# A change to a kernel

A Trainium2 kernel in raw Bass. Each change is traced through the code before it is run; then its result is given, and at the end why.

## The inputs

From the reference program:

~~~python
D_MODEL = 2048
BATCH = 1
SEQ = 256
DEPTH = 1
ATT_HEAD_DIM = 128
ATT_HEADS = D_MODEL // ATT_HEAD_DIM
ATT_KV_HEADS = ATT_HEADS // 4
ATT_GROUP = ATT_HEADS // ATT_KV_HEADS
WINDOW = 128
BLOCK = 128
ROPE_THETA = 10000.0
RWKV_HEAD_DIM = 64
RWKV_HEADS = D_MODEL // RWKV_HEAD_DIM
RWKV_DIM = RWKV_HEADS * RWKV_HEAD_DIM
DECAY_LORA = max(32, int(round(1.8 * D_MODEL ** 0.5 / 32)) * 32)
ICLR_LORA = max(32, int(round(1.8 * D_MODEL ** 0.5 / 32)) * 32)
GATE_LORA = max(32, int(round(0.6 * D_MODEL ** 0.8 / 32)) * 32)
D_FF = 4 * D_MODEL
NORM_EPS = 1e-6
GN_EPS = 64e-5
MASK_VALUE = -1e30
Q_COLS = ATT_HEADS * ATT_HEAD_DIM
KV_COLS = ATT_KV_HEADS * ATT_HEAD_DIM
SHIFT_SIZES = [RWKV_DIM, RWKV_DIM, RWKV_DIM, DECAY_LORA, DECAY_LORA, ICLR_LORA, ICLR_LORA, GATE_LORA]
SHIFT_COLS = sum(SHIFT_SIZES)
IN_SIZES = [Q_COLS, KV_COLS, KV_COLS, SHIFT_COLS, D_MODEL, D_MODEL]
IN_COLS = sum(IN_SIZES)
kernel_name = 'hybrid_swa_rwkv7_sandwich_block'
def setup_inputs(seed: int = 0) -> dict:
    key = jax.random.key(seed)
    ks = jax.random.split(key, 26)
    f32 = jnp.float32
    nrm = lambda k, shape, scale: scale * jax.random.normal(k, shape, f32)
    gain = lambda k: 1.0 + 0.05 * jax.random.normal(k, (DEPTH, D_MODEL), f32)
    return {
        'x': jax.random.normal(ks[0], (BATCH, SEQ, D_MODEL), f32),
        'norm_pre_mix': gain(ks[1]),
        'w_in': nrm(ks[2], (DEPTH, D_MODEL, IN_COLS), D_MODEL ** -0.5),
        'mu_shift': jax.random.uniform(ks[3], (DEPTH, SHIFT_COLS), f32),
        'attn_sink': nrm(ks[4], (DEPTH, ATT_HEADS), 0.5),
        'w0_fwd': jax.random.uniform(ks[5], (DEPTH, RWKV_DIM), f32, -4.0, 0.5),
        'w_up_fwd': nrm(ks[6], (DEPTH, DECAY_LORA, RWKV_DIM), 0.1),
        'w0_bwd': jax.random.uniform(ks[7], (DEPTH, RWKV_DIM), f32, -4.0, 0.5),
        'w_up_bwd': nrm(ks[8], (DEPTH, DECAY_LORA, RWKV_DIM), 0.1),
        'a0_fwd': nrm(ks[9], (DEPTH, RWKV_DIM), 0.1),
        'a_up_fwd': nrm(ks[10], (DEPTH, ICLR_LORA, RWKV_DIM), 0.1),
        'a0_bwd': nrm(ks[11], (DEPTH, RWKV_DIM), 0.1),
        'a_up_bwd': nrm(ks[12], (DEPTH, ICLR_LORA, RWKV_DIM), 0.1),
        'g_up': nrm(ks[13], (DEPTH, GATE_LORA, RWKV_DIM), GATE_LORA ** -0.5),
        'k_k': 0.85 + nrm(ks[14], (DEPTH, RWKV_DIM), 0.05),
        'k_a': 1.0 + nrm(ks[15], (DEPTH, RWKV_DIM), 0.05),
        'r_k': nrm(ks[16], (DEPTH, RWKV_DIM), 0.1),
        'ln_x_gain': gain(ks[17]),
        'ln_x_bias': nrm(ks[18], (DEPTH, RWKV_DIM), 0.01),
        'w_out': nrm(ks[19], (DEPTH, D_MODEL, D_MODEL), D_MODEL ** -0.5),
        'norm_post_mix': gain(ks[20]),
        'norm_pre_ffn': gain(ks[21]),
        'w_ffn_up': nrm(ks[22], (DEPTH, D_MODEL, D_FF), D_MODEL ** -0.5),
        'w_ffn_down': nrm(ks[23], (DEPTH, D_FF, D_MODEL), D_FF ** -0.5),
        'norm_post_ffn': gain(ks[24]),
    }
def setup_inputs(seed=0):
    import zlib
    import numpy as np
    out = dict(_drawn_inputs(seed))
    spreads = {}
    factors = {'attn_sink': 8.0, 'a0_fwd': 2.713, 'a0_bwd': 2.847, 'k_k': 3.049, 'ln_x_bias': 8.0}
    for name, (base, spread) in spreads.items():
        noise = np.random.default_rng([zlib.crc32(name.encode()), seed]).standard_normal(out[name].shape)
        drawn = base * np.exp(spread * noise) if base else spread * noise
        out[name] = __import__('jax').numpy.asarray(drawn.astype(out[name].dtype))
    for name, factor in factors.items():
        out[name] = (out[name] * factor).astype(out[name].dtype)
    return out
~~~

## The kernel

This version passes the check below. Parts that the changes do not touch are left out, as marked.

~~~python
from contextlib import ExitStack
import numpy as np
import concourse.bass as bass
from concourse import mybir
D = 2048
T = 256
P = 128
KT = D // P
HD = 128
KVH = 4
GRP = 4
PAIRS = D // P
# ... lines 13 to 26 left out
C_ID, C_GM, C_CENT, C_HALF, C_SEL = 0, 128, 640, 768, 896
# ... lines 28 to 33 left out
    def __init__(self, sem, per=1, base=0):
        self.sem, self.per, self.base = sem, per, base
    def n(self, count):
        return self.base + count
# ... lines 38 to 75 left out
def block_kernel(nc, I, cst_d, csa_d, lm_d, out_d):
# ... lines 77 to 80 left out
    with ctx:
# ... lines 82 to 94 left out
        small = sb("small", [P, 64])
        cells = sb("cells", [P, 8])
        epsh = sb("epsh", [P, 4])
        diag = sb("diag", [P, 2, P])
        ident = cst[:, C_ID:C_ID + P]
        centred, ones_half, hsel = cst[:, C_CENT:C_CENT + P], cst[:, C_HALF:C_HALF + P], cst[:, C_SEL:C_SEL + 2]
        PB = [ctx.enter_context(nc.psum_tensor(f"bank{b}", [P, 512], f32)) for b in range(8)]
# ... lines 102 to 111 left out
        xtok = sb("xtok", [P, 2, D], stack=att)
# ... lines 113 to 177 left out
        acc = sb("acc", [P, 2, D], stack=ffn)
        hres = sb("hres", [P, 2, D], stack=ffn)
# ... lines 180 to 190 left out
        for name, per in dict(
            ld_x=1, ld_c=1, ld_c2=1, ld_p=1, n_sq=8, n_st=2, n_pow=1, x_n=2, x_tp=1, x_hi=1, x_lo=1, prm_ms=1,
# ... lines 193 to 202 left out
            mg_hi=1, mg_lo=1, mg_last=1, x_free=1, part=1, p_ev=1, p_add=1, o_pl=1, o_cp=1, ld_h=1, ld_g=1, m_h=1,
            h_sc=1, h_tp=1, h_hi=1, h_lo=1, up_re=8, up_sq=8, up_hi=8, up_lo=8, dn_acc=4, f_g=1, f_last=1, f_o=1, ld_g2=1, done=1,
# ... lines 205 to 212 left out
        U_OUT = U_RW + 4 * PAIRS
        U_FF = U_OUT + 16
# ... lines 215 to 232 left out
        def kept(b, n):
            return acc[:, b, 512 * n:512 * n + 512]
        block = ctx.enter_context(nc.Block())
        @block.sync
        def _(sp):
            def load(u_static, u_count, src, n=P, style="B"):
# ... lines 239 to 245 left out
                sp.dma_start(dst, src).then_inc(raw_full[slot].sem, 16)
# ... lines 247 to 250 left out
            for b in range(2):
                sp.dma_start(xtok[:, b, :], I["x"][0][P * b:P * b + P, :]).then_inc(s["ld_x"].sem, 16)
# ... lines 253 to 314 left out
            with sp.Fori(0, FCH, 1) as i:
                for j in range(8):
                    load(U_FF + j, 16 * i + U_FF + j, w_up[:, bass.ds(P * j + 1024 * i, P)].rearrange("(k p) c -> p k c", p=P))
                for j in range(8):
                    nblk, kc = j // 2, j % 2
                    load(U_FF + 8 + j, 16 * i + U_FF + 8 + j,
                         w_dn[bass.ds(512 * kc + 1024 * i, 512), 512 * nblk:512 * nblk + 512].rearrange("(k p) c -> p k c", p=P), style="A")
            sp.wait_ge(s["m_h"].sem, s["m_h"].n(8))
            sp.dma_start(gain[:], I["norm_post_ffn"].partition_broadcast(P)[:, 0, :]).then_inc(s["ld_g2"].sem, 16)
            for b in range(2):
                for half in range(2):
                    sp.wait_ge(s["f_o"].sem, s["f_o"].n(2 * b + half + 1))
                    hs = slice(1024 * half, 1024 * half + 1024)
                    sp.dma_start(out_d[0][b * P:(b + 1) * P, hs], acc[:, b, hs]).then_inc(s["done"].sem, 16)
            sp.wait_ge(s["done"].sem, s["done"].n(64))
        @block.scalar
        def _(act):
# ... lines 332 to 347 left out
            for b in range(2):
                for q in range(4):
                    c = 4 * b + q
                    A.activation(squares_out[:, 512 * c:512 * c + 512], xtok[:, b, 512 * q:512 * q + 512], ACT.Square,
                                 accum_out=small[:, c:c + 1]).then_inc(s["n_sq"].sem, 1)
            def hi_parts(turned, hi, banks, col, k0=0, k1=KT):
                for k in range(k0, k1):
                    act.wait_ge(s[turned].sem, k // 2 + 1)
                    A.activation(xT[:, k, 0, :], banks[(k // 2) % 4][:, T * (k % 2):T * (k % 2) + T], ACT.Copy,
# ... lines 357 to 419 left out
            hi_parts("x_tp", "x_hi", PB[2:6], 80, 0, 8)
            cut_attention(1)
            hi_parts("x_tp", "x_hi", PB[2:6], 80, 8, KT)
# ... lines 423 to 596 left out
                             bias=pB[:, bass.ds(64 + i, 1)]).then_inc(s["y2"].sem, 1)
            for j in range(3):
                dense(j, 0)
                cut_pair(j, 0)
            squares(0)
            dense(3, 0)
            cut_pair(3, 0)
            key_parts(0)
            for j in range(6):
                low_rank(j)
                if j == 2:
                    decays(0)
                    decays_exp(0)
            dense(0, 1)
            act.wait_ge(s["vtp"].sem, s["vtp"].at(0))
            A.activation(Vt[:].rearrange("p a b -> p (a b)"), PB[2][:, T:2 * T], ACT.Copy).then_inc(s["vts"].sem, 1)
            cut_pair(0, 1)
            gate_up(0)
            dense(1, 1)
            cut_pair(1, 1)
            plain(0, 0)
            with act.Fori(0, PAIRS - 2, 1) as i:
                pair(i, i + 1, i + 1, i + 2)
            pair(PAIRS - 2, PAIRS - 1, PAIRS - 1, PAIRS)
            pair(PAIRS - 1, None, PAIRS, PAIRS + 1)
            cut_hi(U_OUT + 8, U_OUT + 8)
            act.wait_ge(s["y5"].sem, s["y5"].n(16))
            merged_hi(15, 16)
            act.dma_start(gain[:], I["norm_post_mix"].partition_broadcast(P)[:, 0, :]).then_inc(s["ld_g"].sem, 16)
            act.dma_start(hres[:], I["x"][0].rearrange("(b p) c -> p b c", p=P)).then_inc(s["ld_h"].sem, 16)
            cut_hi(U_OUT + 9, U_OUT + 9)
            for b in range(2):
                keep_part(1, b)
            for u in range(U_OUT + 10, U_OUT + 14):
                cut_hi(u, u)
            def squares_of(n):
                for b in range(2):
                    if n < 2:
                        act.wait_ge(s["p_add"].sem, s["p_add"].n(2 * n + b + 1))
                        src = kept(b, n)
                    else:
                        act.wait_ge(w_used.sem, w_used.n(U_OUT + 13 + n))
                        src = out_banks(n, 3)[b][:, :]
                    A.activation(junk[:, 2 * n + b, :], src, ACT.Square, accum_out=small[:, 16 + 4 * b + n:17 + 4 * b + n])\
                        .then_inc(s["n_sq"].sem, 1)
            for n in range(3):
                cut_hi(U_OUT + 14 + n, U_OUT + 14 + n)
                squares_of(n)
            squares_of(3)
            cut_hi(U_FF + 1, U_FF + 1)
            def sumsq(src, norm, b, q, scale=1.0):
                col = 16 * norm + 4 * b + q
# ... lines 649 to 656 stand in the diff
                slot = u_static % 4
                act.wait_ge(raw_full[slot].sem, raw_full[slot].n(raw_count(u_static) + (u - u_static) * 4))
                act.wait_ge(w_used.sem, w_used.n(u - 1))
                A.activation(whi[:, u_static % 2, 0:1024], raw[:, slot, 0:1024], ACT.Copy).then_inc(w_hi.sem, 1)
            def chunk(i, last):
                for j in range(16):
                    u = U_FF + j
                    if j < 8:
                        act.wait_ge(w_used.sem, w_used.n(16 * i + u + 1))
                        act.wait_ge(s["up_sq"].sem, s["up_sq"].at(i, j - 1) if j else s["up_sq"].before(i))
                        A.activation(fa[:, j % 2, :], PB[u % 2][:, 0:T], ACT.Relu).then_inc(s["up_re"].sem, 1)
                    if not (last and j >= 14):
                        cut_first(u + 2, 16 * i + u + 2)
                    if j < 8:
                        act.wait_ge(s["up_sq"].sem, s["up_sq"].at(i, j + 1))
                        A.activation(ft[:, j, 0, :], fs[:, j % 2, :], ACT.Copy).then_inc(s["up_hi"].sem, 1)
                    if not (last and j >= 14):
                        cut_hi(u + 2, 16 * i + u + 2, 1)
                    if last and j < 8:
                        act.wait_ge(s["m_h"].sem, s["m_h"].n(8))
                        act.wait_ge(s["n_sq"].sem, s["n_sq"].before(2))
                        sumsq(hres, 2, j // 4, j % 4)
                    if last and j in (11, 13, 15):
                        n = (j - 11) // 2
                        act.wait_ge(s["dn_acc"].sem, s["dn_acc"].at(i, n + 1))
                        for b in range(2):
                            sumsq_last(b, n)
            with act.Fori(0, FCH - 1, 1) as i:
                chunk(i, False)
            chunk(FCH - 1, True)
            for b in range(2):
                act.wait_ge(s["f_last"].sem, s["f_last"].n(b + 1))
                sumsq_last(b, 3)
        @block.vector
        def _(dve):
            V = nc.vector
            def cut_lo(u_static, u, half=None):
                dve.wait_ge(w_hi.sem, w_hi.n(2 * u + (1 if half == 0 else 2)))
                part = {None: slice(0, 2048), 0: slice(0, 1024), 1: slice(1024, 2048)}[half]
                x = V.tensor_tensor(wlo[:, u_static % 2, part], raw[:, u_static % 4, part], whi[:, u_static % 2, part].bitcast(f32),
                                    ALU.subtract)
                if half != 0:
                    x.then_inc(w_lo.sem, 1)
            def rstd(col, norm, eps=EPS):
                dve.wait_ge(s["n_sq"].sem, s["n_sq"].at(norm))
                V.tensor_reduce(small[:, col + 8:col + 10], small[:, col:col + 8].rearrange("p (b q) -> p b q", b=2), AX.X, ALU.add)\
                    .then_inc(s["n_st"].sem, 1)
                dve.wait_ge(s["n_st"].sem, s["n_st"].at(norm, 1))
                V.tensor_scalar(small[:, col + 10:col + 12], small[:, col + 8:col + 10], 1.0 / D, eps, ALU.mult, ALU.add)\
                    .then_inc(s["n_st"].sem, 1)
            V.memset(prow[:], 0.0).then_inc(s["prm_ms"].sem, 1)
            V.memset(epsh[:], -0.5).then_inc(s["exp_ms"].sem, 1)
# ... lines 709 to 714 left out
            def diagonals(norm, col, name):
                dve.wait_ge(s["n_pow"].sem, s["n_pow"].at(norm))
                for b in range(2):
                    V.tensor_scalar(diag[:, b, :], ident, small[:, col + 12 + b:col + 13 + b], None, ALU.mult).then_inc(s[name].sem, 1)
            def lo_parts(hi, lo, banks, col, k0=0, k1=KT):
                for k in range(k0, k1):
                    if k % 2 == 0:
                        dve.wait_ge(s[hi].sem, k + 2)
                    V.scalar_tensor_tensor(xT[:, k, 1, :], banks[(k // 2) % 4][:, T * (k % 2):T * (k % 2) + T], pB[:, col + k:col + k + 1],
                                           xT[:, k, 0, :].bitcast(f32), ALU.mult, ALU.subtract).then_inc(s[lo].sem, 1)
            diagonals(0, 0, "x_n")
            cut_lo(0, 0)
            lo_parts("x_hi", "x_lo", PB[2:6], 80, 0, 8)
            cut_lo(1, 1)
            lo_parts("x_hi", "x_lo", PB[2:6], 80, 8, KT)
# ... lines 730 to 839 left out
            class Prep:
# ... lines 841 to 868 left out
                def products(self, d):
                    w = self.w
                    w("decs", d + 1)
                    for tb in range(2):
                        src = dec[d][:, P * tb:P * tb + P]
                        if d == 0:
                            x = V.tensor_tensor_scan(Pd[0][:, tb, 1:P + 1], src, zero[:], P0SCALE, ALU.mult, ALU.add)
                        else:
                            x = V.tensor_tensor_scan(Pd[1][:, tb, 0:P][:, ::-1], src[:, ::-1], zero[:], P0SCALE, ALU.mult, ALU.add)
# ... lines 878 to 1097 left out
                cut_lo(u, u)
            def add_part(n):
                dve.wait_ge(w_used.sem, w_used.n(U_OUT + 13 + n))
                dve.wait_ge(s["p_ev"].sem, s["p_ev"].n(2 * n + 2))
                for b in range(2):
                    V.tensor_tensor(kept(b, n), kept(b, n), out_banks(n, 3)[b][:, :], ALU.add).then_inc(s["p_add"].sem, 1)
            def scaled(n):
                for b in range(2):
                    dve.wait_ge(s["n_sq"].sem, s["n_sq"].n(8 + 2 * n + b + 1))
                    x = V.tensor_tensor(kept(b, n), out_banks(n, 3)[b][:, :], gain[:, 512 * n:512 * n + 512], ALU.mult)
                x.then_inc(s["o_cp"].sem, 1)
            dve.wait_ge(s["ld_g"].sem, s["ld_g"].n(16))
            for n in range(2):
                add_part(n)
                cut_lo(U_OUT + 14 + n, U_OUT + 14 + n)
            cut_lo(U_FF, U_FF)
            scaled(2)
            scaled(3)
            rstd(16, 1, 4 * EPS)
            dve.wait_ge(s["n_pow"].sem, s["n_pow"].at(1))
            dve.wait_ge(s["ld_h"].sem, s["ld_h"].n(16))
            dve.wait_ge(s["o_cp"].sem, s["o_cp"].n(2))
            dve.wait_ge(s["o_pl"].sem, s["o_pl"].n(4))
            for q in range(4):
                for b in range(2):
                    hs = slice(512 * q, 512 * q + 512)
                    V.scalar_tensor_tensor(hres[:, b, hs], acc[:, b, hs], small[:, 28 + b:29 + b], hres[:, b, hs], ALU.mult, ALU.add)\
                        .then_inc(s["m_h"].sem, 1)
            lo_parts("h_hi", "h_lo", PB[4:8], 96, 0, 8)
            cut_lo(U_FF + 1, U_FF + 1)
            lo_parts("h_hi", "h_lo", PB[4:8], 96, 8, KT)
            def chunk(i, last, first=False):
                for j in range(16):
                    u = U_FF + j
                    if j < 8:
                        dve.wait_ge(s["up_re"].sem, s["up_re"].at(i, j + 1))
                        V.tensor_tensor(fs[:, j % 2, :], fa[:, j % 2, :], fa[:, j % 2, :], ALU.mult).then_inc(s["up_sq"].sem, 1)
                    if not (last and j >= 14):
                        dve.wait_ge(w_hi.sem, w_hi.n(2 * (16 * i + u) + 5))
                        V.tensor_tensor(wlo[:, u % 2, 0:1024], raw[:, (u + 2) % 4, 0:1024], whi[:, u % 2, 0:1024].bitcast(f32), ALU.subtract)
                    if j < 8:
                        dve.wait_ge(s["up_sq"].sem, s["up_sq"].at(i, j + 1))
                        dve.wait_ge(s["up_hi"].sem, s["up_hi"].at(i, j + 1))
                        V.tensor_tensor(ft[:, j, 1, :], fs[:, j % 2, :], ft[:, j, 0, :].bitcast(f32), ALU.subtract).then_inc(s["up_lo"].sem, 1)
                    if not (last and j >= 14):
                        dve.wait_ge(w_hi.sem, w_hi.n(2 * (16 * i + u) + 6))
                        V.tensor_tensor(wlo[:, u % 2, 1024:], raw[:, (u + 2) % 4, 1024:], whi[:, u % 2, 1024:].bitcast(f32), ALU.subtract)\
                            .then_inc(w_lo.sem, 1)
                    if j % 2 == 1 and j > 8:
                        n = (j - 9) // 2
                        if last and n == 0:
# ... lines 1149 to 1154 stand in the diff
                            if first:
                                x = V.tensor_copy(kept(b, n), bank)
                            else:
                                x = V.tensor_tensor(kept(b, n), kept(b, n), bank, ALU.add)
                            if last and n == 3:
                                x.then_inc(s["f_last"].sem, 1)
                        if not (last and n == 3):
                            x.then_inc(s["dn_acc"].sem, 1)
            chunk(0, False, True)
            with dve.Fori(0, FCH - 2, 1) as i:
                chunk(i + 1, False)
            chunk(FCH - 1, True)
            dve.wait_ge(s["ld_g2"].sem, s["ld_g2"].n(16))
            for b in range(2):
                dve.wait_ge(s["f_last"].sem, s["f_last"].n(b + 1))
                x = V.tensor_tensor(fin[:, b, :], kept(b, 3), gain[:, 1536:], ALU.mult)
# ... lines 1171 to 1179 stand in the diff
            for b in range(2):
                finished(acc[:, b, 0:1024], acc[:, b, 0:1024], b, 0, 1024).then_inc(s["f_o"].sem, 1)
                finished(acc[:, b, 1024:1536], acc[:, b, 1024:1536], b, 1024, 1536)
                finished(acc[:, b, 1536:], fin[:, b, :], b, 1536, D).then_inc(s["f_o"].sem, 1)
        @block.gpsimd
        def _(pool):
            Gp = nc.gpsimd
            def power(norm, col):
                pool.wait_ge(s["n_st"].sem, s["n_st"].at(norm))
                Gp.tensor_tensor(small[:, col + 12:col + 14], small[:, col + 10:col + 12], epsh[:, 0:2], ALU.pow).then_inc(s["n_pow"].sem, 1)
            pool.wait_ge(s["exp_ms"].sem, s["exp_ms"].n(1))
            power(0, 0)
            pool.wait_ge(s["ld_c2"].sem, s["ld_c2"].n(32))
            Gp.memset(raw4[:], 0.0).then_inc(s["zr"].sem, 1)
            Gp.memset(lact[:], 0.0).then_inc(s["zr"].sem, 1)
            Gp.memset(zero[:], 0.0).then_inc(s["zr"].sem, 1)
            Gp.memset(Pd[0][:, :, 0:1], P0SCALE).then_inc(s["zr"].sem, 1)
            Gp.memset(Pd[1][:, :, P:P + 1], P0SCALE).then_inc(s["zr"].sem, 1)
            pool.wait_ge(s["prm_ev"].sem, s["prm_ev"].n(3))
            Gp.tensor_scalar(der[:, 0:64], pA[:, 48:112], 0.5, None, ALU.mult).then_inc(s["drv"].sem, 1)
            Gp.tensor_scalar(der[:, 64:80], pB[:, 16:32], 0.5, None, ALU.mult).then_inc(s["drv"].sem, 1)
            Gp.tensor_scalar(der[:, 80:96], pB[:, 16:32], -0.5, 1.0, ALU.mult, ALU.add).then_inc(s["drv"].sem, 1)
            Gp.tensor_scalar(der[:, 96:112], pB[:, 0:16], -1.0, None, ALU.mult).then_inc(s["drv"].sem, 1)
            pool.wait_ge(s["x_tp"].sem, s["x_tp"].n(8))
            for d in range(2):
                Gp.memset(G[:, :, d, :, :], 0.0).then_inc(s["zr"].sem, 1)
            pool.wait_ge(s["ld_c"].sem, s["ld_c"].n(16))
            pool.wait_ge(s["zr"].sem, s["zr"].n(7))
            for d in range(2):
                Gp.tensor_copy(G[:, 0, d, :, :], ident.unsqueeze(1).to_broadcast([P, 4, P])).then_inc(s["drv"].sem, 1)
            blocks = lambda t: t.rearrange("p (a b) -> p a b", a=2)
            def prep(n):
                w = lambda name, k=None: pool.wait_ge(s[name].sem, s[name].at(n, k))
                w("ssm")
                Gp.tensor_tensor(st[:, 4:8], st[:, 0:4], epsh[:, 0:4], ALU.pow).then_inc(s["rs"].sem, 1)
                incl = (Pd[0][:, :, 1:P + 1], Pd[1][:, :, 0:P])
                excl = (Pd[0][:, :, 0:P], Pd[1][:, :, 1:P + 1])
                pool.wait_ge(s["asc"].sem, s["asc"].before(n))
                for d in range(2):
                    w("scan", d + 1)
                    Gp.tensor_tensor(blocks(AR[d][:, 1, :]), blocks(sh[:, 0, :]), incl[d], ALU.mult)
                w("nkk")
                for d in range(2):
                    Gp.tensor_tensor(blocks(AR[d][:, 0, :]), blocks(kk[:]), excl[d], ALU.mult).then_inc(s["ar"].sem, 1)
                w("km2", 2)
                w("ss")
                Gp.tensor_tensor(nb[:, 1, :], km[0][:], km[1][:], ALU.add).then_inc(s["kbs"].sem, 1)
                w("kbs")
                w("rkd")
                Gp.tensor_tensor(rk[:], rk[:], nb[:, 1, :], ALU.mult).then_inc(s["t2"].sem, 1)
            def merged_lo(g, k0, k1):
                pool.wait_ge(s["mg_hi"].sem, s["mg_hi"].n(g + 1))
# ... lines 1232 to 1265 left out
                if isinstance(i, int) and i == PAIRS - 2:
                    merged_lo(2, 8, 12)
                w("vars")
                Gp.tensor_tensor(st[:, 4:8], st[:, 0:4], epsh[:, 0:4], ALU.pow).then_inc(s["vpow"].sem, 1)
            prep(0)
            with pool.Fori(0, PAIRS - 2, 1) as i:
                pair(i, i + 1)
            pair(PAIRS - 2, PAIRS - 1)
            pair(PAIRS - 1, None)
            pool.wait_ge(s["ld_g"].sem, s["ld_g"].n(16))
            for n in range(2):
                for b in range(2):
                    pool.wait_ge(s["n_sq"].sem, s["n_sq"].n(8 + 2 * n + b + 1))
                    Gp.tensor_tensor(kept(b, n), kept(b, n), gain[:, 512 * n:512 * n + 512], ALU.mult).then_inc(s["o_pl"].sem, 1)
            power(1, 16)
            pool.wait_ge(s["ld_g2"].sem, s["ld_g2"].n(16))
            for n in range(3):
                for b in range(2):
                    pool.wait_ge(s["n_sq"].sem, s["n_sq"].n(24 + 2 * n + b + 1))
                    Gp.tensor_tensor(kept(b, n), kept(b, n), gain[:, 512 * n:512 * n + 512], ALU.mult).then_inc(s["f_g"].sem, 1)
            power(3, 48)
        @block.tensor
        def _(pe):
            M = nc.tensor.matmul
            def unit_b(u_static, u, k0=0, k1=KT):
                if k0 == 0:
                    pe.wait_ge(w_lo.sem, w_lo.n(u + 1))
                bank = PB[u_static % 2]
                hi, lo = whi[:, u_static % 2, :], wlo[:, u_static % 2, :]
                for k in range(k0, k1):
                    h, l = hi[:, P * k:P * k + P], lo[:, P * k:P * k + P]
                    M(bank[:, 0:T], h, xT[:, k, 0, :], start=k == 0, stop=False)
                    M(bank[:, 0:T], h, xT[:, k, 1, :], start=False, stop=False)
                    x = M(bank[:, 0:T], l, xT[:, k, 0, :], start=False, stop=k == KT - 1)
                if k1 == KT:
                    x.then_inc(w_used.sem, 1)
            def unit_a(u_static, u, act_tiles, banks, first, last, done=None):
                pe.wait_ge(w_lo.sem, w_lo.n(u + 1))
                hi, lo = whi[:, u_static % 2, :], wlo[:, u_static % 2, :]
                for k in range(4):
                    t = act_tiles[k]
                    for b in range(2):
                        ah, al = t[:, 0, P * b:P * b + P], t[:, 1, P * b:P * b + P]
                        wh, wl = hi[:, 512 * k:512 * k + 512], lo[:, 512 * k:512 * k + 512]
                        f, e = first and k == 0, last and k == 3
                        M(banks[b][:, :], ah, wh, start=f, stop=False)
                        M(banks[b][:, :], ah, wl, start=False, stop=False)
                        x = M(banks[b][:, :], al, wh, start=False, stop=e)
                x.then_inc(w_used.sem, 1)
                return x
            pe.wait_ge(s["ld_c"].sem, s["ld_c"].n(16))
# ... lines 1317 to 1323 stand in the diff
                    if k2 >= 4:
                        pe.wait_ge(s[free].sem, 2 * (k2 - 3))
# ... lines 1326 to 1332 stand in the diff
                        products(k2 - 3)
                for k2 in range(5, 8):
                    products(k2)
            def scores(g, h):
                pe.wait_ge(s["k_r"].sem, s["k_r"].at(g))
                pe.wait_ge(s["q_r"].sem, s["q_r"].at(g, h + 1))
                pe.wait_ge(s["sc_m"].sem, s["sc_m"].at(g, h - 1) if h >= 2 else s["sc_m"].before(g))
                for qb in range(2):
                    x = M(PB[3 + h % 2][:, T * qb:T * qb + T], qr[:, h % 2, P * qb:P * qb + P], kr[:], start=True, stop=True)
                x.then_inc(s["sc"].sem, 1)
            def turn(g, h):
                pe.wait_ge(s["prn"].sem, s["prn"].at(g, h + 1))
                pe.wait_ge(s["p_T"].sem, s["p_T"].at(g, h) if h else s["p_T"].before(g))
                for sbk in range(2):
                    for qb in range(2):
                        x = nc.tensor.transpose(PB[5][:, T * sbk + P * qb:T * sbk + P * qb + P], prb[:, h % 2, qb, P * sbk:P * sbk + P], ident)
                x.then_inc(s["p_tp"].sem, 1)
            def weigh(g, h):
                pe.wait_ge(s["p_T"].sem, s["p_T"].at(g, h + 1))
                pe.wait_ge(s["v_tok"].sem, s["v_tok"].at(g))
                pe.wait_ge(s["o_ev"].sem, s["o_ev"].at(g, h) if h else s["o_ev"].before(g))
                for sbk in range(2):
                    x = M(PB[6][:, 0:T], vtok[:, sbk, :], prT[:, sbk, :], start=sbk == 0, stop=sbk == 1)
                x.then_inc(s["pv"].sem, 1)
            def step(j, g, hg, u_static, i=0):
                u = u_static + 6 * i
                if u_static >= 2:
                    pe.wait_ge(d_evac.sem, d_evac.n(u - 1))
                h = (j + 1) % 6
                if hg is not None and h < 4:
                    unit_b(u_static, u, 0, 4)
                    weigh(hg, h)
                    unit_b(u_static, u, 4, 8)
                else:
                    unit_b(u_static, u, 0, 8)
                if j == 2 and g is not None:
                    pe.wait_ge(d_evac.sem, d_evac.n(u))
                    for tb in range(2):
                        x = nc.tensor.transpose(PB[2][:, P * tb:P * tb + P], vf[:, P * tb:P * tb + P], ident)
                    x.then_inc(s["v_tp"].sem, 1)
                h = (j + 3) % 6
                if hg is not None and h < 4:
                    scores(hg, h)
                unit_b(u_static, u, 8, KT)
# ... lines 1377 to 1383 stand in the diff
                for j in (3, 4, 5):
                    step(j, i, i, j, i)
                for j in (0, 1, 2):
                    step(j, i + 1, i, 6 + j, i)
            for j in (3, 4, 5):
                step(j, KVH - 1, KVH - 1, 18 + j)
            for j in (0, 1, 2):
                step(j, None, KVH - 1, U_GA + j)
            pe.wait_ge(d_evac.sem, d_evac.n(U_GA + 2))
            unit_b(U_GA + 3, U_GA + 3)
            with pe.Fori(0, 3, 1) as i:
                for j in range(4):
                    pe.wait_ge(d_evac.sem, d_evac.n(4 * i + 4 + U_GA + j - 1))
                    unit_b(U_GA + j, 4 * i + 4 + U_GA + j)
            def low_rank(j):
                pe.wait_ge(d_evac.sem, d_evac.n(U_LO + j - 1))
                unit_b(U_LO + j, U_LO + j)
            def out_part(j, k0=0, k1=KT):
                u, (n, kc), banks = U_OUT + j, OUT[j], out_banks(*OUT[j])
                hi, lo = whi[:, u % 2, :], wlo[:, u % 2, :]
                if k0 == 0:
                    pe.wait_ge(w_lo.sem, w_lo.n(u + 1))
                    if kc < 3:
                        pe.wait_ge(s["mg_lo"].sem, s["mg_lo"].n(kc + 1))
                    else:
                        pe.wait_ge(s["mg_lo"].sem, s["mg_lo"].n(4))
                        pe.wait_ge(s["mg_last"].sem, s["mg_last"].n(1))
                for c in range((k0 + 1) // 2, (k1 + 1) // 2):
                    b, k = c // 4, c % 4
                    if k == 0 and j == 0:
                        pe.wait_ge(d_evac.sem, d_evac.n(U_OUT - 1 + b))
                    elif k == 0 and j in (3, 12):
                        pe.wait_ge(s["p_ev"].sem, s["p_ev"].n((1 if j == 3 else 3) + b))
                    t, dst = xT[:, 4 * kc + k, :, P * b:P * b + P], banks[b][:, :]
                    wh, wl = hi[:, 512 * k:512 * k + 512], lo[:, 512 * k:512 * k + 512]
                    fresh = k == 0 and (kc == 0 or n < 2 and kc == 3)
                    ends = k == 3 and (kc == 3 or n < 2 and kc == 2)
                    M(dst, t[:, 0, :], wh, start=fresh, stop=False)
                    M(dst, t[:, 0, :], wl, start=False, stop=False)
                    x = M(dst, t[:, 1, :], wh, start=False, stop=ends)
                    if c == 3 and n < 2 and kc == 2:
                        x.then_inc(s["part"].sem, 1)
                if k1 == KT:
                    x.then_inc(w_used.sem, 1)
            def dense(j, n, k0=0, k1=KT):
                if isinstance(n, int) and n >= PAIRS:
                    out_part(4 * (n - PAIRS) + j, k0, k1)
                    return
                u_static, u = pair_unit(j, n)
                if k0 == 0:
                    pe.wait_ge(d_evac.sem, d_evac.n(u - 1))
# ... lines 1435 to 1437 left out
                for k in range(k0, k1):
                    M(bank[:, :], hi[:, P * k:P * k + P], xT[:, k, :, :], start=k == 0, stop=False)
                    x = M(bank[:, 0:T], lo[:, P * k:P * k + P], xT[:, k, 0, :], start=False, stop=k == KT - 1)
# ... lines 1441 to 1445 left out
            class Prep:
# ... lines 1447 to 1449 left out
                def lora_w(self):
                    n = self.n
                    pe.wait_ge(s["up_ld"].sem, s["up_ld"].n(16 * 5 * n + 80))
                    for q in range(2):
                        x = M(PB[2][:, T * q:T * q + T], upw[0:DL, q, :], lact[0:DL, q, :], start=True, stop=True)
                    inc(x, "lw")
                def lora_a(self):
                    for q in range(2):
                        x = M(PB[3][:, T * q:T * q + T], upw[0:DL, 2 + q, :], lact[0:DL, 2 + q, :], start=True, stop=True)
                    inc(x, "la")
                def squares(self):
                    self.w("sqd")
                    for tb in range(2):
                        x = M(PB[7][:, 2 * tb:2 * tb + 2], sq[:, P * tb:P * tb + P], hsel, start=True, stop=True)
                    inc(x, "ss")
                def norms(self):
                    self.w("rrep")
                    for tb in range(2):
                        x = M(PB[7][:, P * tb:P * tb + P], rep[:, tb, :], ident, start=True, stop=True)
                    inc(x, "rbc")
            class Gram:
# ... lines 1471 to 1473 left out
                def values(self):
                    self.w("shifted")
                    self.w("tws")
                    for tb in range(2):
                        x = M(PB[2][:, T + P * tb:T + P * tb + P], sh[:, 2, P * tb:P * tb + P], centred, start=True, stop=True)
                    inc(x, "vtp")
                def gate(self):
                    self.w("vts")
                    for q in range(2):
                        x = M(PB[2][:, 0:T], upg[:, q, :], gact[:, q, :], start=q == 0, stop=q == 1)
                    inc(x, "lg")
                def heads(self, g):
# ... lines 1486 to 1500 left out
                    for a, src in enumerate((bh[d], kh[d])):
                        for h in range(2):
                            hp = slice(64 * h, 64 * h + 64)
                            x = M(PB[3 + 2 * d + h][:, T * a:T * a + T], src[hp, ts], AR[d][hp, :, ts], start=True, stop=True)
                    inc(x, "gram")
                def bonus(self):
# ... lines 1507 to 1509 left out
                    x = M(PB[7][:, T:2 * T], ones_half, rk[:], start=True, stop=True)
                    inc(x, "bonm")
            def pair(i, n, d1, d2):
# ... lines 1513 to 1522 left out
                def plain(d):
                    w("dt0", d + 1)
                    w("gmask", 6)
                    for q in range(4):
                        x = nc.tensor.transpose(PB[4 - d][:, P * q:P * q + P], inverse_of(q // 2, 2 * d + q % 2).bitcast(f32), ident)
                    inc(x, "d0p")
                def blocks_w(l, d):
# ... lines 1530 to 1536 left out
                    for h in range(2):
                        x = M(in_blocks(PB[4 - d][:, P * h:P * h + P], l), CT[d][:, h, :], woven(Dm, l, 2 * d + h, 1), start=True, stop=True)
                    inc(x, "wmm")
                def blocks_d(l, d):
# ... lines 1541 to 1552 left out
                    for h in range(2):
                        x = M(in_blocks(bt[:, P * h:P * h + P], l), W[d][:, h, :], woven(DT, l, 2 * d + h, 1), start=True, stop=True)
                    inc(x, "dtm")
                    if l < LV - 1:
                        w("tse", nn)
                        for h in range(2):
                            x = M(bd[:, P * h:P * h + P], TS[d][:, h, :], W[d][:, h, :], start=True, stop=True)
# ... lines 1560 to 1574 left out
                for d in range(2):
                    ts = slice(P * d, P * d + P)
                    for a, src in enumerate((kh[d], bh[d])):
                        x = nc.tensor.transpose(PB[3][:, P * (2 * d + a):P * (2 * d + a) + P], src[:, ts], ident)
# ... lines 1579 to 1583 left out
                for c in range(2):
# ... lines 1585 to 1589 left out
                    for d in range(2):
                        tb = c if d == 0 else 1 - c
                        if c == 1:
                            M(PB[4][:, P * d:P * d + P], AS[:, d, 0, :], Sm[:, d, :], start=first, stop=False, skip_group_check=True)
                            first = False
                        for h in range(2):
                            q, o = 2 * tb + h, slice(64 * (2 * d + h), 64 * (2 * d + h) + 64)
                            x = M(PB[4][:, o], gram_of(d, q, 2), Vt[:, tb, 64 * h:64 * h + 64], start=first, stop=False, skip_group_check=True)
# ... lines 1598 to 1604 left out
                    for d in range(2):
                        tb = c if d == 0 else 1 - c
                        for h in range(2):
                            q, e = 2 * tb + h, 2 * d + h
                            x = M(PB[5][:, 64 * e:64 * e + 64], inverse_of(d, q), rhs[:, e, :], start=True, stop=True)
# ... lines 1610 to 1612 left out
                    for d in range(2):
                        tb = c if d == 0 else 1 - c
                        for h in range(2):
                            q, e = 2 * tb + h, 2 * d + h
                            x = M(PB[4][:, 64 * e:64 * e + 64], gram_of(d, q, 0), U[:, c, e, :], start=False, stop=True, skip_group_check=True)
# ... lines 1618 to 1624 left out
                    for d in range(2):
                        tb = c if d == 0 else 1 - c
                        for h in range(2):
                            q, e = 2 * tb + h, 2 * d + h
                            x = M(PB[5][:, T + 64 * e:T + 64 * e + 64], inverse_of(d, q), rhs[:, e, :], start=True, stop=True)
                    inc(x, "dum")
                    dense(c, d2, *cuts[3])
                    if c == 0:
# ... lines 1633 to 1636 left out
                        for d in range(2):
                            o = PB[6][:, P * d:P * d + P]
                            M(o, KB[:, 2 * d, :], Vt[:, d, :], start=True, stop=False)
                            x = M(o, KB[:, 2 * d + 1, :], U[:, 0, 2 * d:2 * d + 2, :].rearrange("p a b -> p (a b)"), start=False, stop=True)
# ... lines 1641 to 1647 left out
                for tb in range(2):
                    ts = slice(P * tb, P * tb + P)
                    d2nd = 1 if tb == 0 else 0
                    M(PB[2][:, ts], Sm[:, d2nd, :], AS[:, d2nd, 1, :], start=True, stop=False, skip_group_check=True)
                    for d in range(2):
                        c = tb if d == 0 else 1 - tb
                        for h in range(2):
                            hp, q = slice(64 * h, 64 * h + 64), 2 * tb + h
                            M(PB[2][hp, ts], Vt[:, tb, hp], gram_of(d, q, 3), start=False, stop=False, skip_group_check=True)
                        for h in range(2):
                            hp, q = slice(64 * h, 64 * h + 64), 2 * tb + h
                            x = M(PB[2][hp, ts], U[:, c, 2 * d + h, :], gram_of(d, q, 1), start=False, stop=d == 1, skip_group_check=True)
# ... lines 1660 to 1665 left out
                w("ysqs")
                for tb in range(2):
                    x = M(PB[7][:, 2 * tb:2 * tb + 2], ysq[:, P * tb:P * tb + P], hsel, start=True, stop=True)
                inc(x, "var")
                if gram:
                    gram.heads(2)
                    gram.gate()
                    gram.heads(3)
                    gram.bonus()
                    dense(2, d2, 0, EARLY)
                else:
                    out_part(6, 4, 12)
                w("vrep")
                for tb in range(2):
                    x = M(PB[7][:, P * tb:P * tb + P], rep[:, tb, :], ident, start=True, stop=True)
                inc(x, "vbc")
            for j in range(4):
                dense(j, 0)
            p0 = Prep(0)
            p0.squares()
            low_rank(0)
            p0.norms()
            low_rank(1)
            low_rank(2)
            pe.wait_ge(s["lo_act"].sem, s["lo_act"].n(2))
            p0.lora_w()
            low_rank(3)
            low_rank(4)
            pe.wait_ge(s["lo_sh"].sem, s["lo_sh"].n(4))
            p0.lora_a()
            low_rank(5)
            dense(0, 1)
            g0 = Gram(0)
            g0.values()
            g0.heads(0)
            g0.heads(1)
            dense(1, 1)
            pe.wait_ge(s["lo_fin"].sem, s["lo_fin"].n(1))
            g0.gate()
            g0.heads(2)
            g0.heads(3)
            g0.bonus()
            dense(2, 1, 0, EARLY)
            with pe.Fori(0, PAIRS - 2, 1) as i:
                pair(i, i + 1, i + 1, i + 2)
            pair(PAIRS - 2, PAIRS - 1, PAIRS - 1, PAIRS)
            pair(PAIRS - 1, None, PAIRS, PAIRS + 1)
            out_part(6, 12, KT)
            for j in range(7, 16):
                out_part(j)
            pe.wait_ge(s["p_add"].sem, s["p_add"].n(4))
# ... lines 1717 to 1723 stand in the diff
                    unit_b(U_FF + j, 16 * i + U_FF + j)
                for j in range(8):
                    n, kc = j // 2, j % 2
                    pe.wait_ge(s["up_lo"].sem, s["up_lo"].at(i, 4 * kc + 4))
                    if kc == 0:
                        pe.wait_ge(s["dn_acc"].sem, s["dn_acc"].at(i, n - 2) if n >= 3 else s["dn_acc"].before(i))
                    x = unit_a(U_FF + 8 + j, 16 * i + U_FF + 8 + j, [ft[:, 4 * kc + k, :, :] for k in range(4)],
                               PB[2 + 2 * (n % 3):4 + 2 * (n % 3)], kc == 0, kc == 1)
            ffn_chunk(0, 1)
            with pe.Fori(0, FCH - 1, 1) as i:
                ffn_chunk(i + 1, 0)
INS = ["x", "norm_pre_mix", "w_in", "mu_shift", "attn_sink", "w0_fwd", "w_up_fwd", "w0_bwd", "w_up_bwd", "a0_fwd", "a_up_fwd",
       "a0_bwd", "a_up_bwd", "g_up", "k_k", "k_a", "r_k", "ln_x_gain", "ln_x_bias", "w_out", "norm_post_mix", "norm_pre_ffn",
       "w_ffn_up", "w_ffn_down", "norm_post_ffn"]
def kernel(**inputs):
    import numpy as _np
    import concourse.bacc as _bacc
    from concourse import mybir as _mybir
    from concourse.bass_utils import run_bass_kernel_spmd as _run
    nc = _bacc.Bacc("TRN2", target_bir_lowering=False, num_devices=1)
    arrays, aps = {}, {}
    c, a, lm = constants()
    for name, arr in [(n, _np.ascontiguousarray(inputs[n])) for n in INS] + [("constants", c), ("attn_constants", a), ("level_masks", lm)]:
        arrays[f"in_{name}"] = arr
        aps[name] = nc.dram_tensor(f"in_{name}", arr.shape, _mybir.dt.from_np(arr.dtype), kind="ExternalInput").ap()
    out = nc.dram_tensor("out", (1, T, D), _mybir.dt.float32, kind="ExternalOutput").ap()
    block_kernel(nc, aps, aps["constants"], aps["attn_constants"], aps["level_masks"], out)
    r = _run(nc, [arrays], core_ids=[0])
    return r.results[0]["out"]
~~~

## The check

Each version is built for the chip and then run in the instruction-level simulator with its race detector on. The run must end, and the outputs must be finite and agree with the reference within bounds. A version can fail by a data race, a semaphore race, a deadlock, NaN or inf, wrong values, a read of memory that it has not written, or a refusal by the build. The simulator fills memory that was never written with NaN and refuses most reads of bytes that still belong to an earlier tile.

## Change 1, to the kernel above

~~~diff
--- before.py
+++ after.py
@@ -649,8 +649,8 @@
                 A.activation(junk[:, 4 * b + q, :], src[:, b, 512 * q:512 * q + 512], ACT.Square, scale=scale,
                              accum_out=small[:, col:col + 1]).then_inc(s["n_sq"].sem, 1)
             def sumsq_last(b, n):
-                act.wait_ge(s["h_sc"].sem, s["h_sc"].n(1))
-                sumsq(acc, 3, b, n, small[:, 44 + b:45 + b])
+                act.wait_ge(s["h_sc"].sem, s["h_sc"].n(2))
+                sumsq(acc, 3, b, n, small[:, 46 + b:47 + b])
             act.wait_ge(w_used.sem, w_used.n(U_FF))
             hi_parts("h_tp", "h_hi", PB[4:8], 96)
             def cut_first(u_static, u):
@@ -1149,6 +1149,8 @@
                             rstd(32, 2)
                             dve.wait_ge(s["n_st"].sem, s["n_st"].at(2))
                             V.reciprocal(small[:, 44:46], small[:, 42:44]).then_inc(s["h_sc"].sem, 1)
+                            dve.wait_ge(s["h_sc"].sem, s["h_sc"].n(1))
+                            V.tensor_tensor(small[:, 46:48], small[:, 44:46], small[:, 10:12], ALU.mult).then_inc(s["h_sc"].sem, 1)
                         dve.wait_ge(w_used.sem, w_used.n(16 * i + u + 1))
                         for b in range(2):
                             bank = PB[2 + 2 * (n % 3) + b][:, :]
@@ -1171,9 +1173,9 @@
             x.then_inc(s["f_g"].sem, 1)
             rstd(48, 3)
             dve.wait_ge(s["n_pow"].sem, s["n_pow"].at(2))
-            dve.wait_ge(s["h_sc"].sem, s["h_sc"].n(1))
-            V.tensor_tensor(small[:, 60:62], small[:, 60:62], small[:, 44:46], ALU.mult).then_inc(s["h_sc"].sem, 1)
             dve.wait_ge(s["h_sc"].sem, s["h_sc"].n(2))
+            V.tensor_tensor(small[:, 60:62], small[:, 60:62], small[:, 46:48], ALU.mult).then_inc(s["h_sc"].sem, 1)
+            dve.wait_ge(s["h_sc"].sem, s["h_sc"].n(3))
             dve.wait_ge(s["f_g"].sem, s["f_g"].n(7))
             def finished(dst, src, b, c0, c1):
                 return V.scalar_tensor_tensor(dst, src, small[:, 60 + b:61 + b], hres[:, b, c0:c1], ALU.mult, ALU.add)
@@ -1317,7 +1319,7 @@
             pe.wait_ge(s["ld_p"].sem, s["ld_p"].n(16 * (len(PARAMS_A) + len(PARAMS_B) + 3)))
             for q in range(3):
                 nc.tensor.transpose(PB[7][:, P * q:P * q + P], prow[:, q, :], ident).then_inc(s["prm_tp"].sem, 1)
-            def token_tiles(src, turn_with, banks, ready, free, done, u_static, u):
+            def token_tiles(src, banks, ready, free, done, u_static, u):
                 products = lambda k2: (pe.wait_ge(s[free].sem, 2 * k2 + 2), unit_b(u_static, u, 2 * k2, 2 * k2 + 2))
                 for k2 in range(KT // 2):
                     ready(k2)
@@ -1326,7 +1328,7 @@
                     for kk_ in range(2):
                         for b in range(2):
                             k = 2 * k2 + kk_
-                            x = M(banks[k2 % 4][:, T * kk_ + P * b:T * kk_ + P * b + P], src[:, b, P * k:P * k + P], turn_with[b],
+                            x = M(banks[k2 % 4][:, T * kk_ + P * b:T * kk_ + P * b + P], src[:, b, P * k:P * k + P], diag[:, b, :],
                                   start=True, stop=True)
                     x.then_inc(s[done].sem, 1)
                     if k2 >= 3:
@@ -1377,7 +1379,7 @@
                 h = (j + 2) % 6
                 if hg is not None and h < 4:
                     turn(hg, h)
-            token_tiles(xtok, [diag[:, 0, :], diag[:, 1, :]], PB[2:6], lambda k2: pe.wait_ge(s["x_n"].sem, 2), "x_lo", "x_tp", 0, 0)
+            token_tiles(xtok, PB[2:6], lambda k2: pe.wait_ge(s["x_n"].sem, 2), "x_lo", "x_tp", 0, 0)
             for j in (1, 2):
                 step(j, 0, None, j)
             with pe.Fori(0, KVH - 1, 1) as i:
@@ -1717,7 +1719,7 @@
             for _ in range(IDLE):
                 M(PB[2][:, 0:P], ident, ident, start=True, stop=True)
             pe.wait_ge(s["o_cp"].sem, s["o_cp"].n(2))
-            token_tiles(hres, [ident, ident], PB[4:8], lambda k2: pe.wait_ge(s["m_h"].sem, s["m_h"].n(2 * (k2 // 2) + 2)), "h_lo", "h_tp", U_FF, U_FF)
+            token_tiles(hres, PB[4:8], lambda k2: pe.wait_ge(s["m_h"].sem, s["m_h"].n(2 * (k2 // 2) + 2)), "h_lo", "h_tp", U_FF, U_FF)
             def ffn_chunk(i, first_unit):
                 for j in range(first_unit, 8):
                     pe.wait_ge(s["up_re"].sem, s["up_re"].at(i, j - 1) if j >= 2 else s["up_re"].before(i))
~~~

### Trace

1. The diff in order.
- ACT `sumsq_last`: waits `h_sc` at 2 instead of 1, and takes its scale from `small[:, 46+b]` instead of `44+b`.
- DVE `chunk`, last trip, n == 0: adds a wait on `h_sc` at 1 and a `tensor_tensor` writing `small[:, 46:48]` from 44:46 and 10:12, with one `h_sc` increment.
- DVE tail: wait at 2 before the product into 60:62, factor 46:48 instead of 44:46, then wait at 3.
- PE `token_tiles`: the parameter `turn_with` goes, and the moving operand is always `diag[:, b, :]`.
- PE x call: same operands as before.
- PE h call: `[ident, ident]` is replaced by `diag`; `hres` into banks 4 to 7.

2. What does `diag` hold? DVE `rstd(0, 0)` puts the sums in 8:10 and mean plus eps in `small[:, 10:12]`. Pool `power(0, 0)` writes 12:14 as `small[:, 10:12]` to the power in `epsh`, which is memset to -0.5. `diagonals` writes `ident` times `small[:, 12 + b]`. So `diag[:, b, :]` carries r0 = (m0 + eps)^-0.5 for token p of block b. `hres` comes from `rearrange("(b p) c -> p b c", p=P)`, and `xtok[:, b, :]` from rows `P * b`. Both give partition p of block b the same token, so the scale meets the right rows.

3. What does this do to the feed-forward values? The transposed h becomes r0·h for each token. `hi_parts` and `lo_parts` apply the per-column gain and leave r0 in place. The up products scale by r0. `ACT.Relu` keeps a positive factor, and `fa * fa` makes it r0². The down products are linear, so `acc` holds r0²·F, where F is the old value.

4. Does the compensation match? On the last trip `rstd(32, 2)` leaves m2 + eps in 42:44, and `V.reciprocal` leaves its inverse in 44:46. The squares behind it are `sumsq(hres, 2, ...)`, taken from unscaled `hres`, so this value is unchanged. The new product is 44:46 times 10:12, or (m0 + eps)/(m2 + eps). Times r0²·F this gives F/(m2 + eps), exactly what was squared before. `rstd(48, 3)` therefore sees the same sum and eps acts on the same magnitude. The tail multiplies 60:62 by 46:48, and `finished` applies that to `acc`, in which r0² remains. The factors cancel. The gain in `kept(b, n)` and `fin` is per column and leaves this alone.

5. Are 10:12 still those values at the end? Printed writers of `small` besides the new product: norm 0 squares 0 to 7, then `power(0, 0)` at 12:14; norm 1 columns 16 to 23, then 24:26, 26:28, 28:30; norm 2 columns 32 to 39, then 40:42, 42:44, 44:46; norm 3 columns 48 to 55, then 56:58, 58:60, 60:62. Nothing printed rewrites 10:12. Columns 46 and 47 lie within `small` [P, 64], have no other printed writer, and are written before their first read. Left-out lines in the attention part cannot be examined for either range.

6. Is `diag` still alive when h is turned? It is allocated beside `small` with no `stack=` argument, unlike `xtok` (`stack=att`) and `acc` (`stack=ffn`). `small` is used to the end from the same kind of allocation. The only printed writer is `diagonals(0, 0, "x_n")`, called once. PE waited on `x_n` at 2 in its own queue before the x tiles, so the write had completed before any later PE read. The left-out lines show neither another writer nor another name for these bytes.

7. `h_sc` count. Increments: reciprocal to 1, new product to 2, tail product to 3. All come from DVE. Waits: DVE 1 before the new product, ACT 2, DVE 2 then 3. Is a wait at 1 or 2 ambiguous? The second increment sits behind the wait for the first, and the third behind a wait at 2, so each value has one meaning. Whether another counter is based on this semaphore is in left-out lines.

8. Same-engine reads of fresh data. The Trainium skill's Vector engine page warns that its pipeline drain does not make a read after write safe without a semaphore. The new product reads 44:46 after `h_sc.n(1)`. Its other input 10:12 came from the `n_st` increment that Pool awaited before `n_pow`, and DVE awaited `n_pow.at(0)` in `diagonals`. The tail reads 60:62 after `n_pow.at(2)`, the third power, and 46:48 after `h_sc` at 2; `finished` reads the result after 3.

9. ACT's side: `sumsq_last` reads `small[:, 46+b:47+b]` as a [P, 1] scale after `h_sc` at 2. The increment is attached to the product that writes it. The first call is at j = 11, n = 0; the final ones, b = 0 and 1 at n = 3, use the same wait. No later write touches 46:48.

10. Could the stronger wait close a cycle? DVE reaches the new product at j = 9 of the last chunk after `n_sq` for norm 2, whose eight `sumsq` calls ACT issues at j = 0 to 7. The added product waits only on DVE's own increment. It comes before the n = 0 `dn_acc`, which ACT awaits at j = 11. ACT's earlier work never waits for `h_sc`. Every arrow points forward.

11. Operand rules. The new product is [P, 2] fp32, both inputs and the output in SBUF starting at partition 0, so the quadrant hazard does not arise. The h matmul has fp32 `hres` as stationary and fp32 `diag` as moving, the form the x tiles already use. Output stays 128 columns in banks 4 to 7, and the `m_h`, `h_lo`, `h_tp` waits remain. Does r0 damage precision? The split is taken after scaling, so hi and lo remain relative to the scaled value; x is roughly unit normal, so r0 is near 1 and no range limit is near.

12. Other callers: both `token_tiles` calls drop the second argument, matching the new signature of seven parameters. `ident` remains used by `diagonals` and the transposes.

13. Weighing: scaling is cancelled in both the sum of squares and the final factor, and no printed ordering gap remains. The riskiest new access is the late PE read of `diag`, closed by the single printed `diagonals(0, 0, "x_n")`, the PE's earlier `x_n` wait and the allocation without a stack. The late read of `small[:, 10:12]` carries similar residual risk from unseen lines. The forecast is a pass.

Verdict before the run: it passes the check (chance of passing: 91 in 100).

### Result

The version passed the check. It also gave the right result on a Trainium2 chip.

## Why change 1 passed

A near version deadlocked:

~~~text
DeadlockException: Deadlock detected!
simulate(): machine quiescent with 59 timeline(s) still parked — deadlock:
  core 0 I-1872: parked on SemWait { wait: SyncWait { sync_type: semaphore, id: 240, ant_name: Some("h_sc"), wait_mode: sem_ge_imm, wait_value: Some(2), wait_reg: None }, receive_overhead_ns: 8 }
  core 0 I-3725: parked on SemWait { wait: SyncWait { sync_type: semaphore, id: 104, ant_name: Some("w_hi"), wait_mode: sem_ge_imm, wait_value: Some(505), wait_reg: None }, receive_overhead_ns: 7 }
[cut]
~~~

From that version to this one:

~~~diff
--- before.py
+++ after.py
@@ -1150,4 +1150,6 @@
                             dve.wait_ge(s["n_st"].sem, s["n_st"].at(2))
                             V.reciprocal(small[:, 44:46], small[:, 42:44]).then_inc(s["h_sc"].sem, 1)
+                            dve.wait_ge(s["h_sc"].sem, s["h_sc"].n(1))
+                            V.tensor_tensor(small[:, 46:48], small[:, 44:46], small[:, 10:12], ALU.mult).then_inc(s["h_sc"].sem, 1)
                         dve.wait_ge(w_used.sem, w_used.n(16 * i + u + 1))
                         for b in range(2):
~~~

The edit scales every transposed token by `small[:, 12 + b]`, so `acc` carries its square. The place most easily broken is the correction: ACT and the DVE tail now need a factor in `small[:, 46:48]` and wait for `h_sc` at 2. In the last chunk, DVE's `V.reciprocal` raises `h_sc` to 1. After `dve.wait_ge(s["h_sc"].sem, s["h_sc"].n(1))`, the `V.tensor_tensor(small[:, 46:48], ...)` writes the factor and raises it to 2.

The near version lacks exactly those two lines. The only remaining `h_sc` increment besides the reciprocal's is the tail product, itself behind a wait at 2. Its message shows a wait for 2 that never ends; this is likely ACT's `sumsq_last` at j = 11. ACT then never issues the cuts of the following units, so the wait for `w_hi` at 505 is likely DVE's at j = 12, a consequence. The deciding rule comes from the code: a semaphore wait needs an increment that can come before it.

The algebra also closes: the product is (m0 + eps)/(m2 + eps), which cancels the square, used both in the sum of squares and in the tail. `diag` has one printed writer, ordered before PE by `x_n`.

The trace in hindsight. The forecast was right. Steps 4, 7 and 10 decided it: the factor cancels, each `h_sc` value has one increment behind it, and the new product waits only for DVE's own reciprocal. The recount agrees: increments 1, 2 and 3, all from DVE; the new product at j = 9, ACT's first wait at j = 11; seven parameters in the new signature.

Step 2 quotes `rstd(0, 0)`, whose call stands in left-out lines. Steps 5 and 6 rest on left-out lines not rewriting `small[:, 10:12]` or `diag`, and step 7 on no other use of `h_sc`. The pass in the simulator and the right result on the chip settle those doubts for these inputs.

To carry over. When a change raises a wait's value and moves its reader to a new factor, find the increment that reaches that value before the wait and is attached to the write of that factor. When a scale is put before a squared ReLU, check that its square is cancelled wherever the result is used.
